# A change to a kernel

A Trainium2 kernel in Tile. Each change is traced through the code before it is run; then its result is given, and at the end why.

## The inputs

From the reference program:

~~~python
D_MODEL = 1024
BATCH = 1
SEQ = 2048
DEPTH = 1
DEC_BATCH = 8
DEC_SEQ = 4
PAST_LEN = 2048
PAGE_SIZE = 128
ATT_HEAD_DIM = 64
ATT_HEADS = (D_MODEL // 2) // ATT_HEAD_DIM
ATT_KV_HEADS = ATT_HEADS // 4
ATT_GROUP = ATT_HEADS // ATT_KV_HEADS
ATT_WIDTH = ATT_HEADS * ATT_HEAD_DIM
WINDOW = 128
NUM_BUCKETS = 32
MAX_DISTANCE = 128
HG_KEY = 128
HG_VAL = 128
HG_HEADS = (D_MODEL // 2) // HG_VAL
HG_WIDTH = HG_HEADS * HG_VAL
HG_FDIM = HG_HEADS * HG_KEY
HG_CHUNK = 64
MIX_WIDTH = ATT_WIDTH + HG_WIDTH
D_FF = ((8 * D_MODEL // 3 + 127) // 128) * 128
CONV_W = 3
RMS_EPS = 1e-6
SPLITS = (ATT_WIDTH, ATT_KV_HEADS * ATT_HEAD_DIM, ATT_KV_HEADS * ATT_HEAD_DIM,
          HG_FDIM, HG_FDIM, HG_WIDTH, HG_WIDTH)
PROJ_WIDTH = sum(SPLITS)
SPLIT_IDX = [sum(SPLITS[:i + 1]) for i in range(len(SPLITS) - 1)]
kernel_name = 'hymba_swa_sink_hgrn2_convffn_step'
_first_inputs = setup_inputs
_narrow_inputs = setup_inputs
~~~

The reference program's inputs, by name, type and shape:

~~~text
x_prompt: float32 [1, 2048, 1024]
x_sample: float32 [8, 4, 1024]
cache_k_win: float32 [1, 8, 128, 2, 64]
cache_v_win: float32 [1, 8, 128, 2, 64]
state_hgrn: float32 [1, 8, 4, 128, 128]
state_conv: float32 [1, 8, 2, 2816]
norm1_g: float32 [1, 1024]
w_in: float32 [1, 1024, 2816]
attn_sinks: float32 [1, 8]
rel_bias: float32 [32, 8]
lb_gamma: float32 [2, 512]
attn_out_g: float32 [1, 512]
hg_out_g: float32 [1, 512]
w_out: float32 [1, 1024, 1024]
norm2_g: float32 [1, 1024]
w_ffn_in: float32 [1, 1024, 5632]
conv_w: float32 [1, 3, 2816]
conv_b: float32 [1, 2816]
w_ffn_out: float32 [1, 2816, 1024]
final_g: float32 [1024]
~~~

## The kernel

This version passes the check below. Parts that the changes do not touch are left out, as marked.

~~~python
from bisect import insort
from contextlib import ExitStack, contextmanager
import numpy as np
import concourse.bass as bass
import concourse.tile as tile
from concourse import mybir
from concourse._compat import with_exitstack
F32 = mybir.dt.float32
F32R = mybir.dt.float32r
I32 = mybir.dt.int32
U8 = mybir.dt.uint8
BF16 = mybir.dt.bfloat16
AF = mybir.ActivationFunctionType
ALU = mybir.AluOpType
AX = mybir.AxisListType
P = 128
NMASK = 5 * 64 + 128
SEQ = 2048
NS = 32
KT = 8
NH = 4
DFF = 2816
NFF = DFF // P
EPS = 1e-6
NEG = -1.0e30
LEVELS = (64, 32, 16, 8, 4)
GROUPS = (2,) * 9 + (4,)
A_ORDER = (6, 7, 8, 9, 10, 11, 12, 13, 0, 1, 2, 3, 4, 5, 14, 15, 16, 17, 18, 19, 20, 21)
MIX_ORDER = (4, 5, 0, 1, 2, 3, 6, 7)
F_ORDER = []
for _g in range(1, len(GROUPS)):
    F_ORDER += [("w_fi", 4 * _g, 1024), ("w_fi", 4 * _g + 1, 1024)]
    F_ORDER += [(f"w_fo{_g - 1}", _v, 512) for _v in range(4)]
    F_ORDER += [("w_fi", 4 * _g + 2 + _i, 1024) for _i in range(2 * GROUPS[_g] - 2)]
F_LAST = [(f"w_fo{len(GROUPS) - 1}", _v, 1024) for _v in range(4)]
XTRA = 544
TQ = [512, 512, 512, 544]
BLK = [[(0, 512)]] * 3 + [[(0, 272), (272, 272)]]
V_N1, V_N2, V_NF, V_AG, V_HG, V_LB, V_CW, V_CB, V_SK, V_SR = 0, 8, 16, 24, 28, 32, 40, 106, 128, 136
V_N = 137
C_ID, C_M1 = 0, 128
C_N = 144
ENG = {mybir.EngineType.PE, mybir.EngineType.DVE, mybir.EngineType.Activation}
@with_exitstack
def hybrid_step(ctx, tc, ins, outs):
    nc = tc.nc
    LOOK, STEP, WAHEAD = 8, 2, 4
    WINDOW, GAP, AHEAD, PEN, SWITCH = 2.0, 0.4, 0.0, 4.0, 1.0
    P_EVAC, P_W, P_SIDE, P_N, P_A, P_H, P_FIN, P_START = 1.0, 0.5, 0.5, 0.5, 0.0, 0.0, 0.0, 0.5
    RESERVE = {"xx": 4}
    NSC = 0
    NORM, MIX = 0, 2
    clk = {"pe": 0.0, "act": 0.0, "dve": 0.0, "pool": 0.0, "sp": 0.0, "link": 0.0}
    wrote, used = {}, {}
    psum = set()
    nc.scalar.preload_act_table_set("natural_log_exp_and_others")
    table = ["e"]
    HOP = {("act", "dve"): 0.14, ("dve", "act"): 0.13, ("pe", "act"): 0.2, ("pe", "dve"): 0.2,
           ("dve", "pe"): 0.26, ("act", "pe"): 0.28}
    tiles, tracked, live, room, left = {}, {}, {}, {}, {}
    class Tile:
        def __init__(self, tag):
            self.tag, self.started, self.freed, self.closed = tag, False, False, False
            self.pend, self.writers = [], 0
    class Lane:
        def __init__(self, prio, background=False, lasting=False):
            self.q, self.tiles, self.kept = [], [], set()
            self.prio, self.background, self.lasting = prio, background, lasting
    class Op:
        def __init__(self, eng, cost, outs, srcs, fn, kind):
            self.eng, self.cost, self.outs, self.srcs, self.fn, self.kind = eng, cost, outs, srcs, fn, kind
            self.lane, self.done = None, False
    lanes = []
    ctx_lane = [None]
    class Part:
        def __init__(self, ap, part):
            self.ap, self.shape, self.dtype, self.name = ap, ap.shape, ap.dtype, f"{ap.tensor.name}#{part}"
        def bitcast(self, dt):
            p = Part(self.ap.bitcast(dt), 0)
            p.name = self.name
            return p
    def plain(a):
        return a.ap if isinstance(a, Part) else a
    def names(*aps):
        return [a.name if isinstance(a, Part) else a.tensor.name for a in aps if isinstance(a, Part) or hasattr(a, "tensor")]
    def tile_of(n):
        if n not in tiles:
            tiles[n] = Tile(None)
        return tiles[n]
    def alloc(pool, shape, dt, tag, name, bufs):
        t = pool.tile(shape, dt, tag=tag, name=name, bufs=bufs)
        n = t.tensor.name
        tiles[n] = Tile(tag)
        tracked.setdefault(tag, {})[n] = tiles[n]
        live.setdefault(tag, 0)
        left.setdefault(tag, [(0.0, "pe")] * bufs)
        room[tag] = bufs
        if ctx_lane[0] is not None:
            ctx_lane[0].tiles.append(n)
        return t
    def free(n, t):
        t.freed = True
        if t.started:
            live[t.tag] -= 1
            insort(left[t.tag], max(wrote.get(n, (0.0, "pe")), used.get(n, (0.0, "pe"))))
        tracked[t.tag].pop(n, None)
    def close(*ts):
        for a in ts:
            n = a if isinstance(a, str) else a.tensor.name
            t = tiles[n]
            t.closed = True
            if not t.pend and not t.freed and t.tag is not None:
                free(n, t)
    def keep(*ts):
        ctx_lane[0].kept.update(names(*ts))
    def ready_at(op):
        t = 0.0
        for n in op.srcs:
            w = wrote.get(n)
            if w:
                t = max(t, w[0] + (HOP.get((w[1], op.eng), 0.2) if w[1] != op.eng else 0.0))
        for n in op.outs:
            for w in (wrote.get(n), used.get(n)):
                if w:
                    t = max(t, w[0] + (HOP.get((w[1], op.eng), 0.2) if w[1] != op.eng else 0.0))
            x = tiles[n]
            if not x.started and x.tag is not None and left[x.tag]:
                w = left[x.tag][0]
                t = max(t, w[0] + (HOP.get((w[1], op.eng), 0.2) if w[1] != op.eng else 0.0))
        return t
    def note(eng, cost, outs, srcs, t):
        if eng == "dma":
            clk["sp"] += 0.48
            clk["link"] += cost
            t = max(t + cost, clk["sp"] + cost, clk["link"]) + 1.9
            for n in outs:
                wrote[n] = (t, eng)
            for n in srcs:
                used[n] = (t, eng)
            return
        clk[eng] = t = t + cost
        for n in srcs:
            used[n] = (t, eng)
        for n in outs:
            wrote[n] = (t, eng)
    def issue(op):
        at = max(ready_at(op), clk.get(op.eng, clk["pe"]))
        for n in {*op.outs, *op.srcs}:
            t = tiles[n]
            if op.lane is not None:
                t.pend.remove(op)
                t.writers -= n in op.outs
            if t.tag is not None and not t.started:
                t.started = True
                live[t.tag] += 1
                left[t.tag].pop(0)
        if op.lane is not None:
            op.lane.q.remove(op)
            if not op.lane.q and not op.lane.lasting:
                lanes.remove(op.lane)
        cost = op.cost
        if op.kind is not None and op.kind != table[0]:
            if op.kind == "e":
                nc.scalar.preload_act_table_set("natural_log_exp_and_others")
            cost += 1.28
            table[0] = op.kind
        note(op.eng, cost, op.outs, op.srcs, at)
        op.fn()
        op.done = True
        for n in {*op.outs, *op.srcs}:
            t = tiles[n]
            if t.closed and not t.pend and not t.freed and t.tag is not None:
                free(n, t)
    def blockers(op):
        b = []
        for n in op.srcs:
            for p in tiles[n].pend:
                if p is op:
                    break
                if n in p.outs:
                    b.append(p)
        for n in op.outs:
            for p in tiles[n].pend:
                if p is op:
                    break
                b.append(p)
        return b
    def blocked(op):
        for n in op.srcs:
            for p in tiles[n].pend:
                if p is op or not tiles[n].writers:
                    break
                if n in p.outs:
                    return True
        for n in op.outs:
            q = tiles[n].pend
            if q and q[0] is not op:
                return True
        return False
    def safe(tag, name):
# ... lines 201 to 204 left out
        for n, t in tracked[tag].items():
# ... lines 206 to 208 left out
            if own.background:
                continue
            ends = t.closed and all(p.lane is own for p in t.pend)
            d = demand.setdefault(own, [])
            if not t.started and n != name:
                d.append((t.pend[0].seq, 1))
            if ends:
# ... lines 216 to 230 left out
    def fits(op):
        for n in (*op.outs, *op.srcs):
            t = tiles[n]
            if t.tag is not None and not t.started:
                if op.lane is not None and op.lane.background and room[t.tag] - live[t.tag] <= RESERVE.get(t.tag, 0):
                    return False
                if not safe(t.tag, n):
                    return False
        return True
    seq = [0]
    def submit(eng, cost, outs, srcs, fn, kind=None):
        op = Op(eng, cost, outs, srcs, fn, kind)
        for n in (*outs, *srcs):
            tile_of(n)
        if ctx_lane[0] is None:
            b = blockers(op)
            if b:
                work(lambda: all(p.done for p in b), {p.lane for p in b})
            work(lambda: fits(op))
            issue(op)
            return
        seq[0] += 1
        op.seq = seq[0]
        op.lane = ctx_lane[0]
        op.lane.q.append(op)
        for n in {*outs, *srcs}:
            tiles[n].pend.append(op)
            tiles[n].writers += n in outs
    def choose(now, wanted=None):
        best, pick = None, None
        for rank, lane in enumerate(lanes):
            for op in lane.q[:LOOK]:
                r = ready_at(op)
                c = clk.get(op.eng, now)
                start = max(r, c)
                if wanted is None:
                    if op.eng == "pe":
                        if r > now + AHEAD:
                            continue
                    elif op.eng != "dma" and (r > now + GAP or start > now + WINDOW):
                        continue
                key = start - lane.prio + 0.02 * rank
                if wanted is not None and lane in wanted:
                    key -= PEN
                if op.kind is not None and op.kind != table[0]:
                    key += SWITCH
                if (best is None or key < best) and not blocked(op) and fits(op):
                    best, pick = key, op
        return pick
    def poll():
        while True:
            op = choose(clk["pe"])
            if op is None:
                return
            issue(op)
    def work(done, wanted=()):
        while not done():
            op = choose(clk["pe"], wanted)
            if op is None:
                raise RuntimeError("no lane can go on: " + str({t: (live[t], room[t]) for t in live}))
            issue(op)
    @contextmanager
    def on(lane):
        old, ctx_lane[0] = ctx_lane[0], lane
        yield
        ctx_lane[0] = old
    def lay(gen, prio=0.0, background=False):
        lane = Lane(prio, background)
        with on(lane):
            for _ in gen:
                pass
        for n in lane.tiles:
            if n not in lane.kept:
                close(n)
        if lane.q:
            lanes.append(lane)
        return lane
    def drain(*ls):
        work(lambda: not any(x.q for x in ls), ls)
    evac = Lane(P_EVAC, lasting=True)
    wlane = Lane(P_W, True, True)
    side = Lane(P_SIDE, lasting=True)
    lanes += [evac, wlane, side]
    def width_of(a):
        return int(np.prod(a.shape[1:]))
    def act(out, in_, func, claim=None, **kw):
        kind = {AF.Exp: "e", AF.Ln: "e", AF.Sigmoid: "s", AF.Silu: "u"}.get(func)
        ptrs = names(kw.get("bias"), kw.get("scale"))
        submit("act", 0.093 * (1 + len(ptrs)) + width_of(out) / 1200, names(out, kw.get("accum_out"), claim),
               names(in_) + ptrs, lambda: nc.scalar.activation(plain(out), plain(in_), func, **kw), kind)
    class Vector:
        def __getattr__(self, op):
            def make(*args, **kw):
                out = kw.get("out", args[0] if args else None)
                srcs = names(*args[1:], *(v for k, v in kw.items() if k not in ("out", "accum_out")))
                rate = 960
                if op in ("tensor_copy", "tensor_scalar"):
                    src = kw.get("in0", args[1] if len(args) > 1 else None)
                    rate *= 1 if src.tensor.name in psum else 2
                ptrs = len(names(kw.get("scalar"), kw.get("scalar1"), kw.get("scalar2")))
                submit("dve", 0.068 + 0.061 * ptrs + width_of(out) / rate, names(out, kw.get("accum_out")), srcs,
                       lambda: getattr(nc.vector, op)(*map(plain, args), **{k: plain(v) for k, v in kw.items()}))
            return make
    dve = Vector()
    def fill(t, v):
        submit("pool", 0.1 + width_of(t) / 1200, names(t), [], lambda: nc.gpsimd.memset(t, v))
    def mm(out, lhsT, rhs, start, stop):
        n = width_of(out)
        m = width_of(lhsT)
        submit("pe", 0.003 + (n / 2400 if lhsT.dtype == F32R else max(m, n) / 600), names(out), names(lhsT, rhs),
               lambda: nc.tensor.matmul(plain(out), lhsT=plain(lhsT), rhs=plain(rhs), start=start, stop=stop))
    def tr(out, in_, identity):
        submit("pe", 0.107, names(out), names(in_, identity), lambda: nc.tensor.transpose(out, in_, identity))
    def dma(dst, src):
        submit("dma", int(np.prod(dst.shape)) * 4 / 330e3, names(dst), names(src), lambda: nc.sync.dma_start(dst, src))
    cst = ctx.enter_context(tc.tile_pool(name="cst", bufs=1))
    wp = ctx.enter_context(tc.tile_pool(name="wp", bufs=2))
    xp = ctx.enter_context(tc.tile_pool(name="xp", bufs=1))
    sp = ctx.enter_context(tc.tile_pool(name="sp", bufs=1))
    pg = ctx.enter_context(tc.tile_pool(name="pg", bufs=1, space=bass.MemoryType.PSUM))
    pm = ctx.enter_context(tc.tile_pool(name="pm", bufs=1, space=bass.MemoryType.PSUM))
    dp = ctx.enter_context(tc.tile_pool(name="dp", bufs=1, space=bass.MemoryType.DRAM))
    NX, NA, NB, NL = 50, 8, 7, 5
    NRAW, NPAIR = 2, 3
    def xx(shape, name, dt=F32):
        return alloc(xp, shape, dt, "xx", name, NX)
    def ta(shape, name, dt=F32):
        return alloc(xp, shape, dt, "ta", name, NA)
    def tb(shape, name, dt=F32):
        return alloc(xp, shape, dt, "tb", name, NB)
    def ld(shape, name, dt=F32):
        return alloc(xp, shape, dt, "ld", name, NL)
    def bank(pool, shape, tag, name, bufs):
        t = alloc(pool, shape, F32, tag, name, bufs)
        psum.update(names(t))
        return t
    def gbank(shape, name):
        return bank(pg, shape, "g", name, 2)
    def obank(shape, name):
        return bank(pm, shape, "o", name, 2)
    def mbank(shape, name):
        return bank(pm, shape, "m", name, 4)
    ctx.enter_context(tc.manual_schedule(engines=ENG))
    def small(shape, name, bufs=4):
        return alloc(sp, shape, F32, "s_" + name, name, bufs)
    def hilo(src, hi, lo):
        act(hi, src, AF.Copy)
        dve.tensor_tensor(out=lo, in0=src, in1=hi.bitcast(F32), op=ALU.subtract)
    order = []
    for half in range(2):
        for q in (2 * half, 2 * half + 1):
            order += [("w_in", u, 1024) for u in A_ORDER]
        first = [("w_fi", u, 1024) for u in range(4)]
        order += [("w_out", u, 1024) for u in range(KT)] * 2 + first * 2
        order += F_ORDER + F_LAST * (half == 0)
    wtiles = {}
    wnext = {"load": 0, "take": 0, "done": 0}
    def prefetch(upto):
        while wnext["load"] < min(upto, len(order)):
            i = wnext["load"]
            name, u, n = order[i]
            with on(wlane):
                raw = alloc(wp, [P, 1024], F32, "raw", f"wr{i}", NRAW)
                hi, lo = (alloc(wp, [P, 1024], F32R, "hl", f"w{c}{i}", 2 * NPAIR) for c in "hl")
                dma(raw[:, :n], ins[name][u])
                act(hi[:, :n], raw[:, :n], AF.Copy, claim=lo)
                dve.tensor_tensor(out=lo[:, :n], in0=raw[:, :n], in1=hi[:, :n].bitcast(F32), op=ALU.subtract)
            close(raw)
            wtiles[i] = (hi, lo)
            wnext["load"] += 1
    def take(name, u, width):
        i = wnext["take"]
        assert order[i][:2] == (name, u), (order[i], name, u)
        prefetch(i + WAHEAD)
        wnext["take"] += 1
        n = order[i][2]
        return tuple(t[:, :n].rearrange("p (k f) -> p k f", f=width) for t in wtiles[i])
    def done():
        while wnext["done"] < wnext["take"]:
            close(*wtiles.pop(wnext["done"]))
            wnext["done"] += 1
    def gemm(out, terms):
        n = 3 * len(terms)
        i = 0
        for wh, wl, xh, xl in terms:
            for a, b in ((wh, xh), (wh, xl), (wl, xh)):
                mm(out, lhsT=a, rhs=b, start=(i == 0), stop=(i == n - 1))
                i += 1
                if i % STEP == 0:
                    poll()
    def tick():
        prefetch(wnext["take"] + WAHEAD)
        poll()
    PARTS = [(0, 128), (128, 128), (256, 256)]
    xraw = []
    vec = cst.tile([P, V_N], F32, tag="vec", name="vec")
    for o, n in PARTS:
        kk = 512 // n
        ts = []
        for k in range(0, KT, kk):
            t = xx([P, kk, n], f"xr0_{o}_{k}_")
            dma(t, ins["x0"][:, k:k + kk, o:o + n])
            ts.append(t)
        xraw.append(ts)
        if o == 0:
            dma(vec, ins["vec"])
            prefetch(2)
            for op in [op for op in wlane.q if op.eng == "dma"]:
                issue(op)
    con = cst.tile([P, C_N], F32, tag="con", name="con")
    dma(con, ins["con"])
    ident = con[:, C_ID:C_ID + P]
    reset = cst.tile([P, XTRA], BF16, tag="reset", name="reset")
    fill(reset, 1.0)
    fill(reset[:, 0:512:P], 0.0)
    fill(reset[:, 512:XTRA:4], 0.0)
    ones = cst.tile([P, P], F32, tag="ones", name="ones")
    fill(ones, 1.0)
    epsc = cst.tile([P, 1], F32, tag="epsc", name="epsc")
    fill(epsc, EPS)
    def rms_rstd(acc, q, dim, name, pcs=None):
        r = tb([P, TQ[q]], f"rs_{name}")
        for o, n in (BLK[q] if pcs is None else pcs):
            ps = mbank([P, n], f"ss_{name}")
            mm(ps, lhsT=ones, rhs=acc[:, o:o + n], start=True, stop=True)
            act(r[:, o:o + n], ps, AF.Ln, scale=1.0 / dim, bias=epsc)
            act(r[:, o:o + n], r[:, o:o + n], AF.Exp, scale=-0.5)
        return r
    def add_square(acc, x, name):
        t = (xx if acc is None and name not in ("an", "n1 ") else tb)([P, x.shape[1]], f"sq_{name.strip()}")
        act(t, x, AF.Square)
        if acc is None:
            return t
        dve.tensor_tensor(out=acc, in0=acc, in1=t, op=ALU.add)
        close(t)
        return acc
    accs = {}
    def squares(q, key, get, n, name=None):
        acc = None
        for k in range(n):
            acc = add_square(acc, get(k), name or key)
        keep(acc)
        accs[key, q] = acc
        yield
    def norm_hilo(q, key, get, n, goff, dim, dst, inplace=False):
        acc = accs.pop((key, q))
        r = rms_rstd(acc, q, dim, f"{key}{q}")
        close(acc)
        yield
        for k in range(n):
            x = get(k)
            h = x if inplace else tb([P, TQ[q]], f"h_{key}{q}")
            dve.scalar_tensor_tensor(out=h, in0=x, scalar=vec[:, goff + k:goff + k + 1], in1=r,
                                     op0=ALU.mult, op1=ALU.mult)
            hi, lo = (xx([P, TQ[q]], f"{c}_{key}{q}_{k}_", F32R) for c in ("hi", "lo"))
            keep(hi, lo)
            hilo(h, hi, lo)
            dst[0].append(hi)
            dst[1].append(lo)
    xn = {}
    def load_x(q, k, alloc=ld):
        t = alloc([P, TQ[q]], f"xr{q}_{k}_")
        dma(t, ins[f"x{q}"][:, k, :])
        return t
    def norm1_sum(q):
        return squares(q, "n1", lambda k: load_x(q, k), KT, name="n1 " if q == 2 else "n1")
    def norm1(q):
        xn[q] = ([], [])
        return norm_hilo(q, "n1", lambda k: load_x(q, k), KT, V_N1, 1024, xn[q], inplace=True)
    def norm1_parts():
        xn[0] = tuple([xx([P, TQ[0]], f"{c}_n10_{k}_", F32R) for k in range(KT)] for c in ("hi", "lo"))
        keep(*xn[0][0], *xn[0][1])
        for i, (o, n) in enumerate(PARTS):
            kk = 512 // n
            sq = [tb([P, kk, n], "sq_n1") for _ in xraw[i]]
            for j, (s, t) in enumerate(zip(sq, xraw[i])):
                if j % 2 == 0:
                    act(s, t, AF.Square)
# ... lines 509 to 512 left out
            ps = mbank([P, n], "ss_n10")
            m = kk * len(sq)
            for k in range(m):
                mm(ps, lhsT=ones, rhs=sq[k // kk][:, k % kk, :], start=(k == 0), stop=(k == m - 1))
            r = tb([P, n], "rs_n10")
            act(r, ps, AF.Ln, scale=1.0 / 1024, bias=epsc)
            act(r, r, AF.Exp, scale=-0.5)
            for k in range(KT):
                h = tb([P, n], "h_n10")
                dve.scalar_tensor_tensor(out=h, in0=xraw[i][k // kk][:, k % kk, :], scalar=vec[:, V_N1 + k:V_N1 + k + 1], in1=r,
                                         op0=ALU.mult, op1=ALU.mult)
                hi, lo = (Part(xs[k][:, o:o + n], i) for xs in xn[0])
                act(hi, h, AF.Copy)
                dve.tensor_tensor(out=lo, in0=h, in1=hi.bitcast(F32), op=ALU.subtract)
            close(*xraw[i])
            yield
    lay(norm1_parts(), P_START)
    lmask = cst.tile([P, NMASK], U8, tag="lmask", name="lmask")
    lmf = xx([P, NMASK], "lmf")
    dma(lmf, ins["lmask"])
    with on(side):
        act(lmask, lmf, AF.Copy)
    close(lmf)
    one_b = xx([32, 392], "one_b")
    dma(one_b, ins["one_b"])
    msk_b = xx([8, 384], "msk_b")
    dma(msk_b, ins["msk_b"])
    anti = xx([P, P], "anti")
    dma(anti, ins["anti"])
    scr = dp.tile([8, 384], F32, tag="scr", name="scr")
    bias = []
    def build_bias():
# ... lines 545 to 557 left out
        for h2 in range(4):
# ... lines 559 to 561 left out
            bt = cst.tile([P, 2, 256], F32, tag=f"bias{h2}", name=f"bias{h2}")
# ... lines 563 to 565 left out
    def bias_sample():
        bias_s = xx([P, 2, 160], "bias_s")
        sel = [ld([4, 4, P], "sel") for _ in range(2)]
        for z in range(2):
            dma(sel[z], ins["sel"][:, 4 * z:4 * z + 4, :])
        sps = mbank([P, 132], "sps")
        for h in range(8):
            mm(sps, lhsT=sel[h // 4][:, h % 4, :], rhs=bias[h // 2][0:4, h % 2, 0:132],
                             start=(h == 0), stop=(h == 7))
        for z in range(2):
            act(bias_s[:, z, 0:P], sps[:, 0:P], AF.Copy)
        bnew = xx([P, 4], "bnew")
        dve.tensor_copy(bnew, sps[:, P:132])
# ... lines 579 to 588 left out
    lbt = cst.tile([P, 3, NH], F32, tag="lbt", name="lbt")
# ... lines 590 to 593 left out
    with on(side):
        dve.tensor_tensor(out=lm, in0=g0, in1=g1, op=ALU.max)
        dve.tensor_tensor(out=e0, in0=g0, in1=lm, op=ALU.subtract)
        dve.tensor_tensor(out=e1, in0=g1, in1=lm, op=ALU.subtract)
        act(e0, e0, AF.Exp)
        act(e1, e1, AF.Exp)
# ... lines 600 to 603 left out
        dve.tensor_scalar(out=lbt[:, 1, :], in0=lm, scalar1=-1.0, scalar2=1.0, op0=ALU.mult, op1=ALU.add)
        dve.tensor_scalar(out=lbt[:, 2, :], in0=lm, scalar1=1.0, scalar2=None, op0=ALU.subtract)
    close(lm, e0, e1)
    ctail = cst.tile([P, NFF, 2], F32, tag="ctail", name="ctail")
# ... lines 608 to 613 left out
    gates = {}
    def prod(q, name, u, w, src, pname):
        xh, xl = src
        for o, n in BLK[q]:
            ps = gbank([P, n], pname)
            gemm(ps, [(w[0][:, k, :], w[1][:, k, :], xh[k][:, o:o + n], xl[k][:, o:o + n]) for k in range(KT)])
            with on(evac):
                yield o, n, ps
            close(ps)
    def att_proj(q):
        T = TQ[q]
        st = {}
        st["k"] = kh, kl = xx([P, T], f"kh{q}", F32R), xx([P, T], f"kl{q}", F32R)
        vt = st["vt"] = xx([P, T], f"vt{q}")
        st["kraw"] = alloc(sp, [P, P + NS], F32, "kraw", "kraw", 1) if q == 3 else None
        for u in range(6):
            if u == 2:
                qo = st["qo"] = alloc(xp, [P, 4, T], F32, "qo", f"qo{q}", 1)
            w = take("w_in", u, P)
            for o, n, ps in prod(q, "w_in", u, w, xn[q], "ga"):
                if u == 0:
                    hi, lo = kh[:, o:o + n], kl[:, o:o + n]
                    act(hi, ps, AF.Copy)
                    dve.tensor_tensor(out=lo, in0=ps, in1=hi.bitcast(F32), op=ALU.subtract)
                    if q == 3 and o > 0:
                        dve.tensor_copy(st["kraw"], ps[:, n - NS - P:n])
                elif u == 1:
                    act(vt[:, o:o + n], ps, AF.Copy)
                else:
                    act(qo[:, u - 2, o:o + n], ps, AF.Copy, scale=0.125)
# ... lines 644 to 650 left out
    def attention(q, st):
        (kh, kl), vt, qo = st["k"], st["vt"], st["qo"]
        kj = kprev[0]
        vp = []
        def pad_v(src):
            vtp = mbank([P, P], "vtp")
            tr(vtp, src, ident)
            v = xx([P, 8, 64], "vpad", F32R)
            fill(v.bitcast(F32), 0.0)
            src = vtp.rearrange("p (a d) -> p a d", a=2)
            act(v[:, 0:4:3, :], src, AF.Copy)
            dve.tensor_tensor(out=v[:, 4:8:3, :], in0=src, in1=v[:, 0:4:3, :].bitcast(F32), op=ALU.subtract)
            return v
# ... lines 664 to 670 left out
        def split_q(j):
            qh, ql = tb([P, 4, P], "qh", F32R), tb([P, 4, P], "ql", F32R)
            hilo(qo[:, :, j * P:(j + 1) * P], qh, ql)
            qhl[j] = (qh, ql)
# ... lines 675 to 716 left out
        def scale(u):
            j, kv, pt, vb, nk, den, es = u
            dve.tensor_tensor(out=den, in0=den, in1=es, op=ALU.add)
            dve.reciprocal(den, den)
            for c in range(4):
                p_ = pt[c // 2][:, c % 2, :]
                if c < NSC:
                    act(p_, p_, AF.Copy, scale=den[:, c:c + 1])
                else:
                    dve.tensor_scalar(out=p_, in0=p_, scalar1=den[:, c:c + 1], scalar2=None, op0=ALU.mult)
            return j, kv, pt, vb, nk
        opsd = {}
        def flip(u, kb):
            j, kv, pt, vb, nk = u
            tp = mbank([P, 4, P], "tp")
            for c in range(4):
                tr(tp[:, c, :], pt[c // 2][:, c % 2, kb * P:(kb + 1) * P], ident)
            th = tb([P, 4, P], "th", F32R)
            tl = tb([P, 4, P], "tl", F32R)
            act(th, tp, AF.Copy)
            dve.tensor_tensor(out=tl, in0=tp, in1=th.bitcast(F32), op=ALU.subtract)
            return u, kb, th, tl
# ... lines 739 to 892 left out
    def bview(t, b, w=512):
        return t[:, :w].rearrange("p (n two b) -> p n two b", two=2, b=b)
    def head_proj(q, h):
        T = TQ[q]
# ... lines 897 to 915 left out
    def gate_pair(q, h):
        T = TQ[q]
        raw = xx([P, T], "graw")
# ... lines 919 to 941 left out
    def hgrn(q, h, sg, qs):
        T = TQ[q]
# ... lines 944 to 951 left out
        A = xx([P, 4, P], "amat")
# ... lines 953 to 968 left out
        def level(b):
            e = ta([P, 512], "lev")
            ev, cv_, qv, kv_ = bview(e, b), bview(cb, b), bview(qs, b), bview(kk, b)
            n = 512 // (2 * b)
            dve.tensor_tensor(out=ev, in0=cv_, in1=cv_[:, :, 0:1, b - 1:b].to_broadcast([P, n, 2, b]), op=ALU.subtract)
            act(ev[:, :, 1, :], ev[:, :, 1, :], AF.Exp)
            act(ev[:, :, 0, :], ev[:, :, 0, :], AF.Exp, scale=-1.0)
            lev[b] = e
        def level2(b):
            ev, qv, kv_ = bview(lev[b], b), bview(qs, b), bview(kk, b)
            dve.tensor_tensor(out=ev[:, :, 1, :], in0=ev[:, :, 1, :], in1=qv[:, :, 1, :], op=ALU.mult)
            dve.tensor_tensor(out=ev[:, :, 0, :], in0=ev[:, :, 0, :], in1=kv_[:, :, 0, :], op=ALU.mult)
        def pairs(b):
            r0 = P - b
            ps = mbank([r0, 4, 64], "lps")
            for c in range(4):
                l = lev[b][:, c * P:(c + 1) * P]
                mm(ps[:, c, :], lhsT=l[:, :r0], rhs=bview(l, b, P)[:, :, 1, :], start=True, stop=True)
            li = LEVELS.index(b)
            m = lmask[:r0, 64 * li:64 * li + 64].rearrange("p (n b) -> p n b", b=b)
            dve.copy_predicated(out=A[:r0].rearrange("p c (n two b) -> p c n two b", two=2, b=b)[:, :, :, 1, :],
                                mask=m.unsqueeze(1).to_broadcast([r0, 4, 64 // b, b]),
                                data=ps.rearrange("p c (n b) -> p c n b", b=b))
# ... lines 992 to 1026 left out
        for c in range(4):
            S = ss[-1]
# ... lines 1029 to 1062 left out
    def hgrn_sample(h, ek, eq, vh):
# ... lines 1064 to 1068 left out
        A = small([NS, NS], "amats", 2)
# ... lines 1070 to 1099 left out
    bm = cst.tile([NS, 8], F32, tag="bm", name="bm")
# ... lines 1101 to 1109 left out
        def early(i):
            if ahead is not None and i == NORM:
                lay(norm1_sum(ahead), P_N, True)
                lay(norm1(ahead), P_N, True)
            if prev is not None and i == MIX:
                lay(split_mix(prev), P_N, True)
# ... lines 1116 to 1126 left out
    def split_mix(q):
        mh, ml = mhl[q] = ([], [])
        for k in MIX_ORDER:
            t = mixt.pop((q, k))
            mh.append(xx([P, TQ[q]], f"mh{q}{k}", F32R))
            act(mh[-1], t, AF.Copy)
            ml.append(xx([P, TQ[q]], f"ml{q}{k}", F32R))
            keep(mh[-1], ml[-1])
            dve.tensor_tensor(out=ml[-1], in0=t, in1=mh[-1].bitcast(F32), op=ALU.subtract)
            close(t)
            yield
    def mixer_out(q):
        t = []
        acc = None
        for u in range(KT):
            xr = ld([P, TQ[q]], f"xo{q}_{u}")
            with on(evac):
                dma(xr, ins[f"x{q}"][:, u, :])
            t.append(xx([P, TQ[q]], f"x1_{q}{u}"))
            w = take("w_out", u, P)
            for o, n, ps in prod(q, "w_out", u, w, mhl[q], "go"):
                dve.tensor_tensor(out=t[u][:, o:o + n], in0=xr[:, o:o + n], in1=ps, op=ALU.add)
            close(xr)
# ... lines 1150 to 1158 left out
    def norm2(q):
        x2[q] = ([], [])
        return norm_hilo(q, "n2", x1[q].__getitem__, KT, V_N2, 1024, x2[q])
    def ffn_in(q, gj, qi, yt, wa, wg, j):
        tap = [vec[:, V_CW + 22 * i + j:V_CW + 22 * i + j + 1] for i in range(3)]
        cb = vec[:, V_CB + j:V_CB + j + 1]
        T = TQ[q]
        a = tb([P, 514], "fa")
        with on(evac):
            act(a[:, 0:2], ctail[:, j, :], AF.Copy)
        parts = [(a[:, 0:512], a[:, 1:513], a[:, 2:514])]
        if q == 3:
            cs = cst_s[0]
            asv = small([P, 8, 6], "fas", 1)
            with on(evac):
                act(asv[:, :, 0:2], cs[:, j, :, :], AF.Copy)
            parts.append((asv[:, :, 0:4], asv[:, :, 1:5], asv[:, :, 2:6]))
        for o, n, ps in prod(q, "w_fi", 0, wa, x2[q], "fpa"):
            m = min(n, 512 - o)
            act(a[:, 2 + o:2 + o + m], ps[:, 0:m], AF.Copy)
            if m < n:
                act(asv[:, :, 2:6], ps[:, m:n].rearrange("p (b t) -> p b t", t=4), AF.Copy)
        s = tb([P, T], "fs")
        outs_ = [s[:, 0:512], s[:, 512:T].rearrange("p (b t) -> p b t", t=4)]
        with on(evac):
            act(ctail[:, j, :], a[:, 512:514], AF.Copy)
            if q == 3:
                act(cs[:, j], asv[:, :, 4:6], AF.Copy)
            for (a0, a1, a2), so in zip(parts, outs_):
                act(so, a2, AF.Identity, scale=tap[2], bias=cb)
                dve.scalar_tensor_tensor(out=so, in0=a1, scalar=tap[1], in1=so, op0=ALU.mult, op1=ALU.add)
# ... lines 1190 to 1194 left out
        if gj % 2 == 0:
            hi, lo = ta([P, T], "fyh", F32R), ta([P, T], "fyl", F32R)
        elif gj == 3:
            hi, lo = xx([P, T], "fyh", F32R), xx([P, T], "fyl", F32R)
        else:
            hi, lo = yt[:, 2 * qi, :T], yt[:, 2 * qi + 1, :T]
        for o, n, ps in prod(q, "w_fi", 0, wg, x2[q], "fpg"):
            dve.tensor_tensor(out=s[:, o:o + n], in0=s[:, o:o + n], in1=ps, op=ALU.mult)
        with on(evac):
            hilo(s, hi, lo)
        close(s)
        return hi, lo
    def y_tile(gj, j, T):
        return alloc(xp, [P, 4, T], F32R, "qo", f"yq{j}", 1) if gj == 1 else None
    def ffn_chunk(qs, gj, j, yt=None, qi0=0, after=None):
        wa = take("w_fi", 2 * j, P)
        wg = take("w_fi", 2 * j + 1, P)
        ys = []
        for qi, q in enumerate(qs):
            ys.append(ffn_in(q, gj, qi0 + qi, yt, wa, wg, j))
            if qi == len(qs) - 1:
                done()
            if after is not None:
                after(q)
            tick()
        return ys
    def add_out(q, u, w, ys, o, n):
        ps = (mbank if room["m"] - live["m"] >= room["o"] - live["o"] else obank)([P, n], "fpo")
        gemm(ps, [(w[0][j], w[1][j], ys[j][0][:, o:o + n], ys[j][1][:, o:o + n]) for j in range(len(ys))])
        t = x1[q][u][:, o:o + n]
        with on(evac):
            dve.tensor_tensor(out=t, in0=t, in1=ps, op=ALU.add)
        close(ps)
    def close_ys(ys):
        for n in {n for chunk in ys for pair in chunk for n in names(*pair)}:
            close(n)
    def ffn_out(qs, gi, ys, sums=False):
        for v in range(4):
            w = take(f"w_fo{gi}", v, 256)
            for qi, q in enumerate(qs):
                for u2 in range(2):
                    f = slice(u2 * P, u2 * P + P)
                    wu = [[t[:, j, f] for j in range(len(ys))] for t in w]
                    for o, n in BLK[q]:
                        add_out(q, 2 * v + u2, wu, [y[qi] for y in ys], o, n)
                    if sums:
                        with on(side):
                            accs["nf", q] = add_square(accs.get(("nf", q)), x1[q][2 * v + u2], "nf")
            done()
            tick()
        close_ys(ys)
    held = []
    def hold_last():
        for v in range(4):
            w = ([], [])
            for c in range(2):
                raw = ld([P, 512], "wk")
                dma(raw, ins[f"w_fo{len(GROUPS) - 1}"][v][:, 512 * c:512 * c + 512])
                hi, lo = xx([P, 512], f"wkh{v}{c}", F32R), xx([P, 512], f"wkl{v}{c}", F32R)
                hilo(raw, hi, lo)
                keep(hi, lo)
                for t, ts in zip((hi, lo), w):
                    t = t.rearrange("p (k f) -> p k f", f=256)
                    ts += [t[:, 0], t[:, 1]]
                yield
            held.append(w)
    def out_last(q, ys, pieces):
        for i, (o, n) in enumerate(pieces):
            acc = None
            for u in range(KT):
                w = [[t[:, P * (u % 2):P * (u % 2) + P] for t in ts] for ts in held[u // 2]]
                add_out(q, u, w, ys, o, n)
                with on(side):
                    acc = add_square(acc, x1[q][u][:, o:o + n], "nf")
            accs["nf", q] = acc
            lay(final(q, o, n), P_N)
    def final(q, o=0, n=0):
# ... lines 1272 to 1276 left out
        yield
        for k in range(KT):
            t = x1[q][k][:, w]
            dve.scalar_tensor_tensor(out=t, in0=t, scalar=vec[:, V_NF + k:V_NF + k + 1], in1=r[:, :n],
# ... lines 1281 to 1284 left out
    cst_s = [None]
    last = len(GROUPS) - 1
    for half in range(2):
        qa, qb = 2 * half, 2 * half + 1
# ... lines 1289 to 1293 left out
        if half == 1:
            work(lambda: not any("bias0" in n for x in lanes for op in x.q for n in op.srcs))
            cst_s[0] = cst.tile([P, NFF, 8, 2], F32, tag="bias0", name="cst_s")
            dma(cst_s[0], ins["conv_s"])
        drain(mixed)
        lay(norm2(qa), P_N)
# ... lines 1300 to 1307 left out
        for gi in range(1, last + 1):
            ys = [ffn_chunk(qs, 0, 2 * gi)]
            ffn_out(qs, *pend)
            if gi == last and half == 0:
                lay(norm1_sum(2), P_N)
            j = 2 * gi + 1
            ys.append(ffn_chunk(qs, 1, j, y_tile(1, j, TQ[qb])))
            pend = (gi, ys)
        ys.append(ffn_chunk(qs, 2, 2 * last + 2))
        def after(q):
            for a in x2.pop(q):
                close(*a)
            if half == 1 and q == qa:
                lay(hold_last(), P_N)
        ys.append(ffn_chunk(qs, 3, 2 * last + 3, after=after))
        if half == 0:
            lay(norm1(2), P_N)
            ffn_out(qs, last, ys, sums=True)
            for q in qs:
                lay(final(q), P_FIN)
                close(*x1[q])
        else:
            out_last(qa, [y[0] for y in ys], [(0, 512)])
            out_last(qb, [y[1] for y in ys], BLK[qb])
    drain(*lanes)
    dma(outs["ncp"], ctail)
    dma(outs["ncs"], cst_s[0])
def _buckets(n):
    n = np.maximum(n, 0)
    nf = np.maximum(n, 1).astype(np.float32)
    large = 16 + (np.log(nf / np.float32(16)) / np.float32(np.log(8.0)) * np.float32(16)).astype(np.int32)
    return np.where(n < 16, n, np.minimum(large, 31))
def _constants():
    con = np.zeros((P, C_N), np.float32)
    con[:, C_ID:C_ID + P] = np.eye(P)
    row = np.arange(P)
    for z in range(2):
        for b in range(8):
            con[:, C_M1 + 8 * z + b] = (row // 32 + 4 * z) == b
    lm = np.zeros((P, NMASK), np.float32)
    s = np.arange(P)[:, None]
    for li, b in enumerate(LEVELS):
        i = np.arange(64)
        t = ((i // b) * 2 * b + b + i % b)[None, :]
        lm[:, 64 * li:64 * li + 64] = (s // (2 * b) == t // (2 * b)) & (s % (2 * b) < b)
    t = np.arange(P)[None, :]
    lm[:, 320:448] = (s // 4 == t // 4) & (s <= t)
    u = np.arange(384)
    dist = 255 - u
    ok = (dist >= 0) & (dist < 128)
    onehot = (np.arange(32)[:, None] == _buckets(dist)[None, :]) & ok[None, :]
    msk = np.broadcast_to(np.where(ok, 0.0, NEG).astype(np.float32), (8, 384)).copy()
    sel = np.zeros((4, 8, P), np.float32)
    for r in range(P):
        t, h = (r % 32) // 8, r % 8
        sel[t, h, r] = 1
    bm = np.zeros((NS, 8), np.float32)
    bm[np.arange(NS), np.arange(NS) // 4] = 1
    return con, lm, onehot.astype(np.float32), msk, sel, bm, np.ascontiguousarray(np.eye(P, dtype=np.float32)[::-1])
def _tile_k(w):
    k = w.shape[0] // P
    return w.reshape(k, P, w.shape[1]).transpose(1, 0, 2).reshape(P, -1)
def _layout(i):
    a = {}
    x = np.concatenate([i["x_prompt"][0], i["x_sample"].reshape(NS, 1024)], 0)
    xt = x.T.reshape(KT, P, SEQ + NS).transpose(1, 0, 2)
    for q in range(4):
        a[f"x{q}"] = np.ascontiguousarray(xt[:, :, 512 * q:512 * q + TQ[q]])
    w = i["w_in"][0]
    qa = [np.concatenate([w[:, 64 * c:64 * c + 64], w[:, 256 + 64 * c:320 + 64 * c]], 1) for c in range(4)]
    units = [_tile_k(w[:, 512:640]), _tile_k(w[:, 640:768])] + [_tile_k(t) for t in qa]
# ... lines 1379 to 1385 left out
    for h in range(4):
        units.append(_tile_k(gh[:, P * h:P * h + P]))
    a["w_in"] = np.stack(units)
    wo = i["w_out"][0]
    rows = [np.concatenate([wo[64 * c:64 * c + 64], wo[256 + 64 * c:320 + 64 * c]], 0) for c in range(4)]
    rows += [wo[512 + P * h:640 + P * h] for h in range(4)]
    wo = np.concatenate([rows[k] for k in MIX_ORDER], 0)
    a["w_out"] = np.stack([_tile_k(wo[:, P * u:P * u + P]) for u in range(KT)])
    wf = i["w_ffn_in"][0]
    units = []
# ... lines 1396 to 1407 left out
    def col(v):
        return v.reshape(-1, P).T
    cw = i["conv_w"][0]
    lb = i["lb_gamma"]
    a["vec"] = np.ascontiguousarray(np.concatenate(
        [col(i["norm1_g"][0]), col(i["norm2_g"][0]), col(i["final_g"]), agp, col(i["hg_out_g"][0]),
         col(lb[0]), col(lb[1]), col(cw[0]), col(cw[1]), col(cw[2]), col(i["conv_b"][0]),
         np.broadcast_to(sink[None, :], (P, 8)), np.tile(sink, 16)[:, None]], 1))
# ... lines 1416 to 1424 left out
OUTS = {
    "y0": (P, KT, 512), "y1": (P, KT, 512), "y2": (P, KT, 512), "y3": (P, KT, 544),
    "nkp": (P, P), "nvp": (P, P), "nks": (P, NS), "nvs": (P, NS),
    "nkc": (P, 8, 124), "nvc": (124, 8, P), "nsp": (P, 4, P), "nss": (P, 4, 8, P),
# ... lines 1429 to 1432 left out
    def kv(t):
        return t.T.reshape(1, 1, P, 2, 64)
    def kvs(c, n):
        return np.concatenate([c, n.T.reshape(8, 4, P)], 1).reshape(1, 8, P, 2, 64)
# ... lines 1437 to 1444 left out
def kernel(**inputs):
# ... lines 1446 to 1449 left out
    ins = {n: nc.dram_tensor("in_" + n, a.shape, mybir.dt.from_np(a.dtype), kind="ExternalInput").ap()
           for n, a in arrays.items()}
    outs = {n: nc.dram_tensor("out_" + n, s, F32, kind="ExternalOutput").ap() for n, s in OUTS.items()}
    with tile.TileContext(nc) as tc:
        hybrid_step(tc, ins, outs)
    r = run_bass_kernel_spmd(nc, [{"in_" + n: a for n, a in arrays.items()}], core_ids=[0])
    got = r.results[0]
    res = _unlayout({n: np.asarray(got["out_" + n]) for n in OUTS})
    return tuple(np.ascontiguousarray(t, dtype=np.float32) for t in res)
~~~

## The check

Each version is built for the chip and then run in the instruction-level simulator with its race detector on. The run must end, and the outputs must be finite and agree with the reference within bounds. A version can fail by a data race, a semaphore race, a deadlock, NaN or inf, wrong values, a read of memory that it has not written, or a refusal by the build. The simulator fills memory that was never written with NaN and refuses most reads of bytes that still belong to an earlier tile. Tile gives a tile its slot at its first write; tiles of one tag take their slots in the order in which the code first writes them, while other ready work may be reordered; a deadlock over slots is found when the kernel is built.

## Change 1, to the kernel above

~~~diff
--- before.py
+++ after.py
@@ -53,6 +53,7 @@
     clk = {"pe": 0.0, "act": 0.0, "dve": 0.0, "pool": 0.0, "sp": 0.0, "link": 0.0}
     wrote, used = {}, {}
     psum = set()
+    IN_ORDER = "claims of weight tiles"
     nc.scalar.preload_act_table_set("natural_log_exp_and_others")
     table = ["e"]
     HOP = {("act", "dve"): 0.14, ("dve", "act"): 0.13, ("pe", "act"): 0.2, ("pe", "dve"): 0.2,
@@ -133,16 +134,18 @@
             clk["sp"] += 0.48
             clk["link"] += cost
             t = max(t + cost, clk["sp"] + cost, clk["link"]) + 1.9
-            for n in outs:
-                wrote[n] = (t, eng)
             for n in srcs:
                 used[n] = (t, eng)
+            for n in outs:
+                if n != IN_ORDER:
+                    wrote[n] = (t, eng)
             return
         clk[eng] = t = t + cost
         for n in srcs:
             used[n] = (t, eng)
         for n in outs:
-            wrote[n] = (t, eng)
+            if n != IN_ORDER:
+                wrote[n] = (t, eng)
     def issue(op):
         at = max(ready_at(op), clk.get(op.eng, clk["pe"]))
         for n in {*op.outs, *op.srcs}:
@@ -284,11 +287,16 @@
                 return
             issue(op)
     def work(done, wanted=()):
+        n = 0
         while not done():
             op = choose(clk["pe"], wanted)
             if op is None:
                 raise RuntimeError("no lane can go on: " + str({t: (live[t], room[t]) for t in live}))
             issue(op)
+            n += 1
+        if n:
+            drained.append((n, round(clk["pe"])))
+    drained = []
     @contextmanager
     def on(lane):
         old, ctx_lane[0] = ctx_lane[0], lane
@@ -316,7 +324,8 @@
     def act(out, in_, func, claim=None, **kw):
         kind = {AF.Exp: "e", AF.Ln: "e", AF.Sigmoid: "s", AF.Silu: "u"}.get(func)
         ptrs = names(kw.get("bias"), kw.get("scale"))
-        submit("act", 0.093 * (1 + len(ptrs)) + width_of(out) / 1200, names(out, kw.get("accum_out"), claim),
+        submit("act", 0.093 * (1 + len(ptrs)) + width_of(out) / 1200,
+               names(out, kw.get("accum_out"), claim) + [IN_ORDER] * (claim is not None),
                names(in_) + ptrs, lambda: nc.scalar.activation(plain(out), plain(in_), func, **kw), kind)
     class Vector:
         def __getattr__(self, op):
@@ -341,8 +350,10 @@
                lambda: nc.tensor.matmul(plain(out), lhsT=plain(lhsT), rhs=plain(rhs), start=start, stop=stop))
     def tr(out, in_, identity):
         submit("pe", 0.107, names(out), names(in_, identity), lambda: nc.tensor.transpose(out, in_, identity))
-    def dma(dst, src):
-        submit("dma", int(np.prod(dst.shape)) * 4 / 330e3, names(dst), names(src), lambda: nc.sync.dma_start(dst, src))
+    def dma(dst, src, claim=None):
+        eng = nc.sync if dst.dtype == src.dtype else nc.gpsimd
+        submit("dma", int(np.prod(dst.shape)) * 4 / 330e3, names(dst, claim) + [IN_ORDER] * (claim is not None), names(src),
+               lambda: eng.dma_start(dst, src))
     cst = ctx.enter_context(tc.tile_pool(name="cst", bufs=1))
     wp = ctx.enter_context(tc.tile_pool(name="wp", bufs=2))
     xp = ctx.enter_context(tc.tile_pool(name="xp", bufs=1))
@@ -383,6 +394,8 @@
         first = [("w_fi", u, 1024) for u in range(4)]
         order += [("w_out", u, 1024) for u in range(KT)] * 2 + first * 2
         order += F_ORDER + F_LAST * (half == 0)
+    again = {(name, u) for name, u, n in first} | {("w_in", u) for u in A_ORDER} | {("w_out", u) for u in range(KT)}
+    split = {}
     wtiles = {}
     wnext = {"load": 0, "take": 0, "done": 0}
     def prefetch(upto):
@@ -390,12 +403,20 @@
             i = wnext["load"]
             name, u, n = order[i]
             with on(wlane):
-                raw = alloc(wp, [P, 1024], F32, "raw", f"wr{i}", NRAW)
                 hi, lo = (alloc(wp, [P, 1024], F32R, "hl", f"w{c}{i}", 2 * NPAIR) for c in "hl")
-                dma(raw[:, :n], ins[name][u])
-                act(hi[:, :n], raw[:, :n], AF.Copy, claim=lo)
-                dve.tensor_tensor(out=lo[:, :n], in0=raw[:, :n], in1=hi[:, :n].bitcast(F32), op=ALU.subtract)
-            close(raw)
+                if (name, u) in split:
+                    for t, d in zip((hi, lo), split[name, u]):
+                        dma(t, d, claim=lo)
+                else:
+                    raw = alloc(wp, [P, 1024], F32, "raw", f"wr{i}", NRAW)
+                    dma(raw[:, :n], ins[name][u])
+                    act(hi[:, :n], raw[:, :n], AF.Copy, claim=lo)
+                    dve.tensor_tensor(out=lo[:, :n], in0=raw[:, :n], in1=hi[:, :n].bitcast(F32), op=ALU.subtract)
+                    close(raw)
+                    if (name, u) in again:
+                        split[name, u] = [dp.tile([P, 1024], F32, tag=f"{name}{u}{c}", name=f"{name}{u}{c}") for c in "hl"]
+                        for t, d in zip((hi, lo), split[name, u]):
+                            dma(d, t.bitcast(F32))
             wtiles[i] = (hi, lo)
             wnext["load"] += 1
     def take(name, u, width):
@@ -1332,6 +1353,8 @@
     drain(*lanes)
     dma(outs["ncp"], ctail)
     dma(outs["ncs"], cst_s[0])
+    if drained:
+        print("drained", drained)
 def _buckets(n):
     n = np.maximum(n, 0)
     nf = np.maximum(n, 1).astype(np.float32)
~~~

### Trace

**Step 1. The diff, hunk by hunk.**
- `IN_ORDER` is a string used as a pseudo tile name.
- `note` swaps its loops and skips `wrote[IN_ORDER]`.
- `work` counts issues into `drained`, which is printed at the end.
- `act` with a `claim` adds `IN_ORDER` to its outs.
- `dma` gains `claim` and picks `nc.gpsimd` when the dtypes differ.
- `again` and `split` are new. `again` holds 4 w_fi, 22 w_in and 8 w_out keys.
- `prefetch` allocates hi/lo (tag `hl`, 6 slots) first. A key in `split` is reloaded from DRAM. Otherwise it goes through `raw` (2 slots), and a key in `again` is also copied out to two DRAM tiles in `dp`, 68 tiles in all.
- A final print is added.

**Step 2. `IN_ORDER` in the bookkeeping.** Could the pseudo tile break a lookup? `submit` calls `tile_of(n)`, which makes `Tile(None)`. In `issue`, `t.tag is not None` is false, so there is no `live` or `left` traffic. `fits` skips it for the same reason. `blocked` requires `q[0] is op` for outs, so claims go in submission order. `ready_at` finds neither `wrote` nor `used` for it. It only orders claims.

**Step 3. `note` and `drained`.** Swapping the two loops writes different dictionaries, so the result is the same. `drained` is bound when the body runs past `work`, before any call of it. The first possible call comes from `fill` and similar submissions much later. The print emits no instruction.

**Step 4. Engine and dtype of the reload.** `dma(t, d, claim=lo)` has t as F32R and d as F32, so `nc.gpsimd` is chosen. The Trainium skill's page on DMA says a float32r destination always casts and that a cast needs the software path on GpSimd, so this choice is legal. The copy out is `dma(d, t.bitcast(F32))`, F32 to F32, issued on `nc.sync`, also legal. Every key in `again` has n = 1024, so whole tiles are defined once act and dve have run.

**Step 5. Duplicate names in outs.** The second reload gives `names(lo, lo)`. `submit` appends through the set `{*outs, *srcs}` and `issue` removes through a set, so the count in `pend` stays one. No fault here.

**Step 6. Pair parity of `hl`.** Could hi be freed without lo, leaving `left["hl"]` one short? A claim takes two slots, and `done()` closes both tiles. The new reads may sit in `pend` at that time. `choose` exempts "dma" from the GAP and WINDOW tests, so each `poll()` issues any unblocked copy among the first 8 of the lane. `gemm` polls every 2 matmuls, 12 times per block. By the time weight i is in use, its copies are at or near the head of `wlane.q`, so in steady state both are issued before the close. The unseen lines of `safe` are not needed for this.

**Step 7. Steady-state order of a copy out.** For a middle weight, say i = 10, the queue holds: dma raw, act hi, dve lo, dma out hi, dma out lo. `blocked(op)` for the copy of hi walks `tiles[hi].pend`, meets act with hi in `p.outs`, and returns True until act is issued. The copy of lo is likewise held by act (through the claim) and by dve. The order is therefore enforced by `blocked`, which is called only in `choose`. Does any path issue a lane operation without `choose`?

**Step 8. The one direct path.** In the load of x0, at o == 0:

`prefetch(2)`
`for op in [op for op in wlane.q if op.eng == "dma"]:`
`    issue(op)`

`issue` tests neither `blocked` nor `fits`. Before the change, `wlane.q` held, for weights 0 and 1, dma raw, act, dve; the filter caught only the two raw loads, which depend on nothing.

Now by hand. `order[0]` is ("w_in", 6, 1024) and `order[1]` is ("w_in", 7, 1024). `split` is empty, so both take the else branch. Both keys are in `again`. The queue after `prefetch(2)`:
- 0: dma wr0, 1: act wh0, 2: dve wl0, 3: dma w_in6h from wh0, 4: dma w_in6l from wl0
- 5: dma wr1, 6: act wh1, 7: dve wl1, 8: dma w_in7h from wh1, 9: dma w_in7l from wl1

`submit` for a dma stores the string "dma" as `eng`, so the filter takes entries 0, 3, 4, 5, 8, 9. They are issued in that order while entries 1, 2, 6 and 7 remain queued.

**Step 9. What entry 3 does when issued.** `t.pend.remove(op)` works. wh0 is not started, so `live["hl"]` becomes 1 and `left` pops one; after entries 4, 8 and 9 it is 4 of 6, so no Python error arises. `op.fn()` then runs `nc.sync.dma_start(d, hi.bitcast(F32))`. At that point in the traced program no instruction has written wh0. The act comes later, when `choose` picks entry 1. Tile derives dependencies from the order of tracing, so this read has no writer before it, and the later act becomes a write after a read rather than its source. Nothing places the copy after the act.

The tile gets its slot only at its first write, so the copy names a tile that holds no written bytes. The same holds for wl0, wh1 and wl1.

**Step 10. Later consequences.** The reloads of w_in 6 and 7 for the second q would bring these unwritten bytes into hi and lo, and the matmuls would spread them. That is far behind the first reads. The other lane copies go through `choose` and are ordered. A cyclic wait at entry 3 is not shown by any printed line.

**Step 11. Weighing.** The certain fault, on every schedule, is the set of four copies traced ahead of the writes of their sources. It is met at the kernel's start. Wrong values or NaN in outputs would come only afterwards, and a refusal by the builder for a tile read before any write would be the same fault found earlier. The expected failure is a read of memory that was never written, at the copy of wh0 into `w_in6h`.

Verdict before the run: it reads memory that it has not written, or goes out of bounds (chance of passing: 3 in 100).

### Result

The version read memory that it had not written, or went out of bounds.

~~~text
RuntimeError: Attempt to read data for sbuf tensor wh0_84 (id: 9) accessed memory that's uninitialized
~~~

## Trying a fix

Steps 8 and 9 found it: the message's `wh0_84` is the tile `wh0`, read by the copy into `w_in6h`. A repair must keep the direct loop to copies with no queued writer; its filter is the one place that bypasses `blocked`.

~~~diff
--- before.py
+++ after.py
@@ -457,5 +457,5 @@
             dma(vec, ins["vec"])
             prefetch(2)
-            for op in [op for op in wlane.q if op.eng == "dma"]:
+            for op in [op for op in wlane.q if op.eng == "dma" and not blocked(op)]:
                 issue(op)
     con = cst.tile([P, C_N], F32, tag="con", name="con")
~~~

The list is built before any issue, so `blocked` sees the act that writes `wh0` and claims `wl0`, and likewise for weight 1. All four copies stay queued; the two raw loads pass, since their input has no writers. Later copies already go through `choose`. The patch adds no tile. Left over are the risks hidden by the early stop: reloads on the GpSimd queue beside the fills, slot order of `hl`, and copies still pending at a close. These look ordered by the claims. Chance of passing: 81 in 100.

The patched version passed the check.

The run confirms that the copies pass the check once they wait for their writers; the patched version was not run on a chip. The patch cures the fault and gives up no part of the change: the raw loads are still issued early. The try calls the filter "the one place that bypasses `blocked`", which holds only for operations queued on a lane. `submit` outside a lane also calls `issue(op)` without it, but first waits for its `blockers`.

## Why change 1 failed

Program order comes from `issue`, which tests neither `blocked` nor `fits`; inside a lane only `choose` asks them. In the passing kernel the direct loop met only raw loads, which have no source in the lane. A chip would be harmed too (not run): the copies would store whatever bytes the slots held, and the reloads of `w_in` 6 and 7 for the three later q would feed them to the matmuls.

The trace in hindsight. The verdict before the run was right, by the right cause. Steps 8 and 9 decided it.

Step 3 is false: "The first possible call comes from `fill` and similar submissions much later". `submit` outside a lane always calls `work(lambda: fits(op))`, so the first call comes from the first `dma(t, ins["x0"]...)`, before `prefetch(2)`. `drained` is bound by then all the same.

Step 6's order follows from the code: the first matmul that reads `lo` waits in `submit` until the writer of `lo` has been issued, and the next `poll()` in `gemm` then issues both copies from the head of the lane, before `done()` closes the pair. The result settles step 11's doubt whether the build would refuse first: it did not. The patched version's pass bears out that the remaining copies are ordered.

To carry over. When a change queues a new kind of dependent operation on a lane, look for every caller of `issue` that bypasses `choose`, and rerun its filter by hand over the new queue contents.
